# A change to a kernel

A Trainium2 kernel in raw Bass. Each change is traced through the code before it is run; then its result is given, and at the end why.

## The inputs

From the reference program:

~~~python
D_MODEL = 1024
BATCH = 1
SEQ = 256
DEPTH = 1
HEAD_DIM = 64
N_BRANCH = 4
BRANCH_WIDTH = D_MODEL // 2
SWA_HEADS = BRANCH_WIDTH // HEAD_DIM
SWA_KV_HEADS = SWA_HEADS // 4
SWA_WINDOW = 128
SWA_BLOCK = 128
CONV_CH = BRANCH_WIDTH
CONV_WIDTH = 31
FOX_HEADS = BRANCH_WIDTH // HEAD_DIM
FOX_QBLOCK = 128
FOX_FGATE_BIAS = 3.0
MOBA_HEADS = BRANCH_WIDTH // HEAD_DIM
MOBA_BLOCK = 256
MOBA_TOPK = 3
MOBA_QCHUNK = 128
D_FF = 2816
FFN_CONV_WIDTH = 3
REL_BUCKETS = 32
REL_MAX_DIST = 128
N_BIAS_HEADS = SWA_HEADS + MOBA_HEADS
EPS = 1e-6
NEG = -1e30
IN_SIZES = (
    SWA_HEADS * HEAD_DIM, SWA_KV_HEADS * HEAD_DIM, SWA_KV_HEADS * HEAD_DIM,
    2 * CONV_CH,
    FOX_HEADS * HEAD_DIM, FOX_HEADS * HEAD_DIM, FOX_HEADS * HEAD_DIM, FOX_HEADS,
    MOBA_HEADS * HEAD_DIM, MOBA_HEADS * HEAD_DIM, MOBA_HEADS * HEAD_DIM,
    N_BRANCH * D_MODEL,
)
D_IN = sum(IN_SIZES)
IN_SPLITS = tuple(int(s) for s in np.cumsum(IN_SIZES)[:-1])
CHUNK = 64
Q_BLOCK = 128
X_HEADS = 4
def setup_inputs(seed=0):
    out = dict(first_inputs(seed))
    for name, value in second_inputs(seed + 1).items():
        if name != "x":
            out[name + "_2"] = value
    return out
def setup_inputs(seed=0):
    import zlib
    import numpy as np
    out = dict(_drawn_inputs(seed))
    spreads = {}
    factors = {'sinks': 3.907,
     'lambda_k2_2': 3.256,
     'xattn_norm_g_2': 5.12,
     'mem_norm_g_2': 5.295,
     'b_gu_2': 47.185,
     'b_down_2': 54.216,
     'final_norm_g_2': 7.928,
     'ffn_norm_g_2': 6.332,
     'b_router_2': 8.0}
    for name, (base, spread) in spreads.items():
        noise = np.random.default_rng([zlib.crc32(name.encode()), seed]).standard_normal(out[name].shape)
        drawn = base * np.exp(spread * noise) if base else spread * noise
        out[name] = __import__('jax').numpy.asarray(drawn.astype(out[name].dtype))
    for name, factor in factors.items():
        out[name] = (out[name] * factor).astype(out[name].dtype)
    return out
~~~

## The kernel

This version passes the check below. Parts that the changes do not touch are left out, as marked.

~~~python
import math
from contextlib import ExitStack
import concourse.bass as bass
import numpy as np
from concourse import mybir
F32 = mybir.dt.float32
F32R = mybir.dt.float32r
I32 = mybir.dt.int32
ALU = mybir.AluOpType
ACT = mybir.ActivationFunctionType
AX = mybir.AxisListType
P = 128
S = 256
TT = S // P
D = 1024
KT = D // P
BR = D // 2
BT = BR // P
# ... lines 19 to 27 left out
EPS1, EPS2 = 1e-6, 1e-5
NEG = -1e30
DIFF_H, DIFF_V = 4, 128
# ... lines 31 to 35 left out
NE, TOPK = 32, 4
ALPHA, LIMIT = 1.702, 7.0
CAP = 64
BATCH = 4
OVER = S * TOPK // (CAP + 1)
# ... lines 41 to 46 left out
SLOT = 2048
RING = 4
HIGHS = 3
# ... lines 50 to 59 left out
    half = ROT // 2
# ... lines 61 to 115 left out
    def step(self, *name):
        self.count += self.by
        if name:
            self.at[name] = self.count
        return self.handle, self.by
# ... lines 121 to 127 left out
    def __init__(self, engine, passed=None):
        self.engine, self.passed = engine, dict(passed or {})
    def wait_ge(self, done, value):
        if self.passed.get(done, 0) < value:
            self.passed[done] = value
            self.engine.wait_ge(done.handle, value)
# ... lines 134 to 138 left out
        self.idle, self.until = list(range(8)), [[] for _ in range(8)]
    def take(self, q, name, place=0):
        b = self.idle.pop(place)
        for done, step in self.until[b]:
            q.wait_ge(*done[step])
        self.of[name] = b
    def give(self, name, *until):
        b = self.of[name]
        self.until[b] = until
        self.idle.append(b)
class Split:
    def __init__(self, hi, lo):
        self.hi, self.lo = hi, lo
    def __getitem__(self, where):
        return Split(self.hi[where], self.lo[where])
def tiles(ap, n):
    return ap.rearrange("p (n s) -> p n s", n=n)
def hybrid_moe_program(nc, a, out, const_cols):
    ctx = ExitStack()
    with ctx:
        def sem(name):
            return ctx.enter_context(nc.semaphore(name))
        pe, act, dve, pool = (Done(sem(n)) for n in ("pe_done", "act_done", "dve_done", "pool_done"))
        over_pe, over_act, over_dve = (Done(sem(n)) for n in ("over_pe_done", "over_act_done", "over_dve_done"))
        def load_sem(name):
            return Done(sem(name + "_landed"), 16)
        first_in, x_in, rest_in, rows_in, relb_in, bfg_in, sinks_in, wfc_in, lams_in, wrt_in, brt_in, pos_in = (
            load_sem(n) for n in ("first", "x", "rest", "rows", "relb", "bfg", "sinks", "wfc", "lams", "wrt", "brt", "pos"))
        diag_out, fox_in, mem_in, bias_landed, bdn_in, fg_in, out_stored = (
# ... lines 168 to 171 left out
        def at(name, col, n, parts=P, dt=F32):
# ... lines 173 to 176 left out
        CONST, COLS = 0, -(-n_const // 8) * 8
        X = COLS + 4 * P
        H = X + KT * S
        HH = H + KT * S
        RSTD = HH + KT * S
# ... lines 182 to 184 left out
        HIGH0 = RING0 + RING * SLOT
        AR = HIGH0 + HIGHS * SLOT
        AREAS = 53184 - AR
        const_sb = at("const_sb", CONST, n_const)
        cols_sb = at("cols_sb", COLS, 4 * P)
# ... lines 190 to 192 left out
        hs = Split(tiles(rounded("h_hi", HH, KT * S), KT), tiles(rounded("h_lo", H, KT * S), KT))
        rstd, mean_sb = at("rstd", RSTD, S), at("mean", RSTD + S, S)
# ... lines 195 to 197 left out
        banks = Banks()
        def bank(name):
            return bank_t[banks.of.get(name, 0)]
        sm_at = [SML]
        def small(name, n, parts=P, dt=F32):
            col = sm_at[0]
            sm_at[0] += -(-n // 8) * 8
            assert sm_at[0] <= POSI
            return at(name, col, n, parts, dt)
# ... lines 207 to 209 left out
        ident, ones = C("ident"), C("ones")
        rows = [
# ... lines 212 to 221 left out
        col_at, n_rows = {}, []
# ... lines 223 to 229 left out
        def col(name, i=0):
            return cols_sb[:, col_at[name] + i:col_at[name] + i + 1]
# ... lines 232 to 238 left out
        wrt = small("wrt", KT * NE).rearrange("p (k n) -> p k n", k=KT)
        brt = small("brt", NE)
        spare, half_b = small("spare", 1), small("half_b", 32)
        eps_col = {EPS1: small("eps1", 1), EPS2: small("eps2", 1)}
        FORGET = sm_at[0]
# ... lines 244 to 249 stand in the diff
        YT = AR + 2560
        yt = tiles(at("yt", YT, 16 * S), 16)
        GATE = YT + 16 * S
        gate = tiles(at("gate", GATE, 32 * S), 32)
        diag_const = at("diag_const", GATE, 2 * TOEP)
        QKV = GATE + 32 * S
        free = [QKV]
        def area(name, n, parts=P):
            c = free[0]
            free[0] += n
            assert free[0] <= AR + AREAS, (name, free[0] - AR - AREAS)
            return at(name, c, n, parts)
# ... lines 262 to 287 left out
        free[0] = QKV
# ... lines 289 to 293 left out
        MEM = AR + AREAS - 3 * SLOT
        MEMX, MEMT, MEMN = MEM, MEM + SLOT, MEM + 2 * SLOT
        memx = at("memx", MEMX, SLOT).rearrange("p (t d) -> p t d", t=TT)
        memt, memn = tiles(at("memt", MEMT, SLOT), KT), tiles(at("memn", MEMN, SLOT), KT)
# ... lines 298 to 302 left out
        free[0] = GATE + FT * S
# ... lines 304 to 306 left out
        free[0] = QKV
# ... lines 308 to 310 left out
        free[0] = GATE
        up, uq, uk = (tiles(area(n, BT * S), BT) for n in ("up", "uq", "uk"))
        uv = area("uv", TT * BR).rearrange("p (t n) -> p t n", t=TT)
        MIX = free[0]
        mix = tiles(area("mix", KT * S), KT)
        mix_s = Split(tiles(rounded("mix_hi", HH, KT * S), KT), tiles(rounded("mix_lo", MIX, KT * S), KT))
# ... lines 317 to 320 left out
        two = [at(f"two{i}", AR + 2 * S + i * (16 + S), 16 + S) for i in range(2)]
        rot_tmp = [at(f"rot_tmp{i}", AR + (5 + i) * S, S) for i in range(4)]
        cq, co = memt, mix
        es = [at(f"es{i}", GATE + i * 512, 512) for i in range(2)]
# ... lines 325 to 331 stand in the diff
        def expert_table(name, n=NE):
            return area(name, TT * n).rearrange("p (t n) -> p t n", t=TT)
        logit, mask, tmp, tmp2, gates_x, shift_x = (
            expert_table(n) for n in ("logit", "mask", "tie", "tie2", "gates_x", "shift_x"))
# ... lines 336 to 338 left out
        cnt, scal = area("cnt", NE), area("scal", 16)
        gates_e = area("gates_e", S)[0:NE, :]
        fg_row = at("fg_row", X - D, D)
# ... lines 342 to 352 left out
        xg = [tiles(at(f"xg{i}", c, KT * BATCH * CAP), KT) for i, c in enumerate((H, X))]
# ... lines 354 to 356 left out
        bdn = at("bdn", free[0], D)[0:NE, :]
        hbT = area("hbT", 512)
        y_hi, y_lo = rounded_area("y_hi", 512), rounded_area("y_lo", 512)
# ... lines 360 to 364 left out
        y_sb = at("y_sb", H, TT * D).rearrange("p (t d) -> p t d", t=TT)
# ... lines 366 to 368 left out
        def unit(name, transfers, split=True):
# ... lines 370 to 394 left out
        for n in MIX_ORDER:
            for half in range(2):
                w_br, cs = a["w_br"][0, n], slice(half * 512, (half + 1) * 512)
# ... lines 398 to 432 left out
        for i in range(4):
            columns(("co", i), a["w_co_2"][0], i * 256)
# ... lines 435 to 441 stand in the diff
        high_r = [rounded(f"high{i}", HIGH0 + i * SLOT, SLOT) for i in range(HIGHS)]
        slot_of = {}
# ... lines 444 to 450 left out
        def after_all(q, point):
            for d in ENDS:
                q.wait_ge(*d[point])
# ... lines 454 to 479 left out
        def tensor_program(e):
            q = Waits(e)
            def matmul(o, lhs, rhs, start, stop):
                return e.matmul(o, lhs, rhs, start=start, stop=stop, skip_group_check=True)
# ... lines 484 to 498 left out
            def sums(norm, dst, i, last=False):
                if i == 0:
                    banks.take(q, (norm, "sums"))
                b = bank((norm, "sums"))
                q.wait_ge(*sq_by(norm, i)["square", norm, i])
                for k in (2 * i, 2 * i + 1):
                    m = matmul(b[:, 0:S], ones, dst[:, k, :], k == 0, k == KT - 1)
# ... lines 506 to 516 stand in the diff
                            q.wait_ge(*ready(k))
                            m = thrice(b[:, j * S:(j + 1) * S], w[:, k, j * P:(j + 1) * P], src[:, k, :],
                                       k == 0 and j == 0, k == KT - 1)
                m.then_inc(*pe.step(*name))
                banks.give(name, until)
# ... lines 522 to 698 left out
            def add_residual(w, src, ready, norm):
                for i in range(4):
                    project((w, i), src, ready, (dve, ("residual", w, i)))
                    if i:
                        sums(norm, h, i - 1)
                sums(norm, h, 3)
# ... lines 705 to 713 left out
                w = Split(*(tiles(t, 2) for t in (parts_of(("down", i)).hi, parts_of(("down", i)).lo)))
# ... lines 715 to 826 left out
            for two_heads in ((0, 1), (2, 3)):
# ... lines 828 to 832 left out
                for head in two_heads:
                    cross_turn(head)
# ... lines 835 to 867 stand in the diff
            matmul(b[:, 0:NE], C("tri"), mask[:, 0, :], True, True)
            matmul(b[:, NE:2 * NE], C("tri"), mask[:, 1, :], True, False)
            matmul(b[:, NE:2 * NE], ones, mask[:, 0, :], False, True)
# ... lines 871 to 880 stand in the diff
                for j in range(2):
                    k = 2 * r + j
                    for i, part in enumerate((ht_hi, ht_lo)):
                        for t in range(TT):
                            q.wait_ge(*((act, dve)[i][("h_tok hi", "h_tok lo")[i], t, k // 4]))
                            m = matmul(into[:, j * S:(j + 1) * S], part[:, t, k * P:(k + 1) * P], sel[:, t, :],
                                       i == 0 and t == 0, i == 1 and t == TT - 1)
                m.then_inc(*pe.step("pick", batch, r))
# ... lines 889 to 897 left out
            def bias(n):
# ... lines 899 to 910 left out
            def turn_hidden(q, n):
                mine, acts, dves = engines_of(n)
# ... lines 913 to 920 left out
            def down(q, n, u):
                mine, acts, dves = engines_of(n)
                q.wait_ge(*acts["hbT", n])
                wv = tiles(full_of(("dn", n, u)), 2)
                q.wait_ge(*landed(("dn", n, u)))
                for kk in range(2):
                    f = 2 * u + kk
                    lhs = hbT[:, f % 4 * P + f // 4 * CAP:f % 4 * P + (f // 4 + 1) * CAP]
                    for rows_, c in sides:
                        m = matmul(b_down[rows_, :], lhs, wv[:, kk, c:c + 512], f == 0, f == KT - 1)
                m.then_inc(*mine.step("dn", n, u))
# ... lines 932 to 966 stand in the diff
                    for k in (0, 1):
                        q.wait_ge(*act["xg", n // BATCH, k // 2])
                        gate_up(q, n, k, xg[n // BATCH % 2][:, k, n % BATCH * CAP:(n % BATCH + 1) * CAP])
                if n >= 2:
                    scatter(q, n - 2)
                if 0 < n < NE:
                    rows_of(n)
                if n:
# ... lines 975 to 989 stand in the diff
            scatter(q, NE - 1)
# ... lines 991 to 1032 left out
        def sync_program(e):
# ... lines 1034 to 1045 left out
            idle = [(f"ring{i}", None) for i in range(RING)]
            def load(q, name, transfers, used_by):
                slot, until = idle.pop(0)
# ... lines 1049 to 1056 left out
            for name, transfers in units.items():
                if name == ("uq", 0):
                    idle.append(("late4", "block2"))
                    idle.append(("late5", "block2"))
# ... lines 1061 to 1066 stand in the diff
                    idle.append(("memt", (pe, ("cscores", X_H - 1))))
                load(q, name, transfers, pe)
# ... lines 1069 to 1073 left out
            def load_dn(q, n, u, src):
                load(q, ("dn", n, u), [(lambda s: tiles(s, 2), src)], engines_of(n)[0])
            for n in range(NE + 1):
# ... lines 1077 to 1084 stand in the diff
                o = Waits(e, q.passed)
                o.wait_ge(*over_dve["owners"])
                for i in range(OVER):
# ... lines 1088 to 1091 left out
                        load_dn(o, NE + i, u, w_dn[bass.ds(own, 1), u * 256:(u + 1) * 256, :]
                                .rearrange("o (k p) n -> p (o k) n", p=P))
# ... lines 1094 to 1100 stand in the diff
            q.wait_ge(*dve["relb ones"])
            e.dma_start(relb[0:BUCKETS, :], a["rel_bias"]).then_inc(*relb_in.step("relb"))
            e.dma_start(bfg, a["b_fgate"][0].rearrange("(h o) -> h o", o=1)).then_inc(*bfg_in.step("bfg"))
            e.dma_start(sinks, a["sinks"][0:1, :].broadcast_to([P, SWA_H])).then_inc(*sinks_in.step("sinks"))
            e.dma_start(wfc, w_in[:, OFF["fc"]:OFF["fc"] + FOX_H].rearrange("(k p) n -> p k n", p=P)).then_inc(*wfc_in.step("wfc"))
            for i, n in enumerate(("lambda_q1_2", "lambda_k1_2", "lambda_q2_2", "lambda_k2_2")):
                e.dma_start(lams[:, i * HD:(i + 1) * HD], a[n][0:1, :].broadcast_to([P, HD])).then_inc(*lams_in.step("lams"))
            e.dma_start(wrt, a["w_router_2"][0].rearrange("(k p) n -> p k n", p=P)).then_inc(*wrt_in.step("wrt"))
# ... lines 1109 to 1129 left out
            def split_branch(n):
                cs = slice(BT * n, BT * (n + 1))
# ... lines 1132 to 1217 left out
        def scalar_program(e):
            q = Waits(e)
            split_done = [0]
            def af(o, i, f, **k):
                return e.activation(o, i, f, **k)
            def ahead(name, more=2):
                for u in split_order[split_done[0]:split_at[name] + more + 1]:
                    split_done[0] += 1
                    hi, full = high_r[split_at[u] % HIGHS], full_of(u)
                    q.wait_ge(*landed(u))
                    if split_at[u] >= HIGHS:
                        q.wait_ge(*pe[split_order[split_at[u] - HIGHS]])
                    for half in range(2):
                        cs = slice(half * 1024, (half + 1) * 1024)
                        af(hi[:, cs], full[:, cs], ACT.Copy).then_inc(*act.step("hi", u, half))
            def sqrt_table():
                af(spare[0:1, 0:1], ones[0:1, 0:1], ACT.Sqrt).then_inc(*act.step())
            def evac(name, dst, src, step, scale=None):
                q.wait_ge(*pe[step])
                if scale is None:
                    af(dst, src, ACT.Copy).then_inc(*act.step(*name))
                else:
                    af(dst, src, ACT.Copy, scale=scale).then_inc(*act.step(*name))
            def two_of(name):
                return tiles(bank(name)[:, :], 2)
# ... lines 1243 to 1246 left out
            def root(norm, eps, over):
                q.wait_ge(*pe["sums", norm])
                q.wait_ge(*dve["eps"])
                if over:
                    q.wait_ge(*dve["h", over, 7])
                af(rstd, bank((norm, "sums"))[:, 0:S], ACT.Sqrt, bias=eps_col[eps]).then_inc(*act.step("root", norm))
# ... lines 1253 to 1309 left out
            def gates(i):
# ... lines 1311 to 1314 left out
                for j in range(2):
                    af(gate[:, 2 * i + j, :], two_of(name)[:, j, :], ACT.Tanh, bias=half_b[:, 2 * i + j:2 * i + j + 1],
                       scale=0.5).then_inc(*act.step("gz", i))
# ... lines 1318 to 1342 left out
            def round_branch(n):
                cs = slice(BT * n, BT * (n + 1))
# ... lines 1345 to 1382 left out
            af(cosine, posf, ACT.Sin, scale=0.5).then_inc(*act.step("half sine"))
            def expert_biases():
                af(owners, C("owners").rearrange("p (c n) -> p c n", c=2), ACT.Copy).then_inc(*act.step("owners"))
                q.wait_ge(*bias_landed["bias"])
                for i in range(2):
                    af(bias_r[:, i * 512:(i + 1) * 512], bias_in[i], ACT.Copy).then_inc(*act.step("bias hi", i))
# ... lines 1389 to 1396 stand in the diff
                sqrt_table()
            act.mark("ln2 start")
            add_residual("out", "ln2_g")
# ... lines 1400 to 1488 left out
            for two_heads in ((0, 1), (2, 3)):
                for head in two_heads:
# ... lines 1491 to 1494 left out
                    for t in range(TT):
                        af(es[head % 2][:, t * S:(t + 1) * S], b[:, t * S:(t + 1) * S], ACT.Exp, bias=st[:, t:t + 1],
                           accum_out=st[:, 2 + t:3 + t]).then_inc(*act.step("cexp", head))
                if two_heads[0] == 0:
                    memory_unit(7)
                for head in two_heads:
                    if head >= 2:
                        q.wait_ge(*pe["cheads", head - 2])
                    evac(("cprobs", head), ps[head % 2], bank(("cprobs", head))[:, :], ("cprobs", head))
                for head in two_heads:
                    q.wait_ge(*dve["cheads", head])
# ... lines 1506 to 1528 stand in the diff
                af(th_e, ga, ACT.Tanh, scale=ALPHA / 2).then_inc(*mine.step("tanh", n))
            def hidden(q, n):
                pes, mine, dves = engines_of(n)
                q.wait_ge(*pes["hT", n])
                af(hbT, b_down[:, :], ACT.Copy).then_inc(*mine.step("hbT", n))
            def weighted(q, n):
                pes, mine, dves = engines_of(n)
                q.wait_ge(*pes["dn", n, 3])
# ... lines 1537 to 1543 stand in the diff
                    hidden(q, n - 1)
                if n < NE:
# ... lines 1546 to 1548 left out
                if n < NE - BATCH:
                    chosen(n // BATCH + 1, n % BATCH, b_pick)
            q.wait_ge(*dve["flag"])
            with e.If(e.value_load(flag_sb[0:1, 0:1], min_val=0, max_val=S) > 0):
# ... lines 1553 to 1571 stand in the diff
            def tt(o, i, j, op):
                return e.tensor_tensor(o, i, j, op)
            def ts(o, i, s1, op1, s2=None, op2=None):
                if op2 is None:
                    return e.tensor_scalar(o, i, s1, None, op1)
                return e.tensor_scalar(o, i, s1, s2, op1, op2)
            def stt(o, i, s, j, op1, op2):
                return e.scalar_tensor_tensor(out=o, in0=i, scalar=s, in1=j, op0=op1, op1=op2)
            def own():
                q.wait_ge(*dve.last())
            def ahead(name, more=2):
                for u in split_order[split_done[0]:split_at[name] + more + 1]:
                    split_done[0] += 1
                    hi, full, lo = high_r[split_at[u] % HIGHS], full_of(u), parts_of(u).lo
                    for half in range(2):
                        cs = slice(half * 1024, (half + 1) * 1024)
                        q.wait_ge(*act["hi", u, half])
                        tt(lo[:, cs], full[:, cs], hi[:, cs], ALU.subtract).then_inc(*dve.step("lo", u, half))
            def two_of(name):
                return tiles(bank(name)[:, :], 2)
            def evac(name, dst, src, step):
                q.wait_ge(*pe[step])
                e.tensor_copy(dst, src).then_inc(*dve.step(*name))
            def squares(norm, dst, src, i, ready):
# ... lines 1596 to 1598 left out
            def apply(norm, src, dst, lo=None, steps=None):
                for k in range(KT + 2) if steps is None else steps:
                    if k == 0:
                        q.wait_ge(*act["root", norm])
                        e.reciprocal(rstd, rstd).then_inc(*dve.step("rstd", norm))
                        own()
                    if k < KT:
                        stt(dst[:, k, :], src[:, k, :], col(norm, k), rstd, ALU.mult, ALU.mult).then_inc(*dve.step("h", norm, k))
                    if lo is not None and k >= 2:
                        q.wait_ge(*act["h hi", norm, k - 2])
                        tt(lo[:, k - 2, :], dst[:, k - 2, :], hs.hi[:, k - 2, :], ALU.subtract).then_inc(
                            *dve.step("h split", norm, k - 2))
# ... lines 1611 to 1779 left out
            for i in range(2):
                own()
                tt(lprod, lams[:, 2 * i * HD:(2 * i + 1) * HD], lams[:, (2 * i + 1) * HD:(2 * i + 2) * HD], ALU.mult).then_inc(
                    *dve.step())
                own()
                e.tensor_reduce(lamv[:, i:i + 1], lprod, AX.X, ALU.add).then_inc(*dve.step("lambda sums"))
            q.wait_ge(*act["lambda exp"])
# ... lines 1787 to 1792 stand in the diff
            ts(posf, posf, C("freq"), ALU.mult).then_inc(*dve.step())
            own()
            magic = 1.5 * 2 ** 23
            ts(turns, posf, 1.0 / (2 * math.pi), ALU.mult, magic, ALU.add).then_inc(*dve.step())
            own()
            ts(turns, turns, magic, ALU.subtract).then_inc(*dve.step())
# ... lines 1799 to 1807 left out
            ts(cosine, cosine, -2.0, ALU.mult, 1.0, ALU.add).then_inc(*dve.step("cosine"))
            def add_residual(w, norm, scale=None):
                after_all(q, NORM_START[norm])
                for i in range(4):
                    xs = x[:, 2 * i:2 * i + 2, :]
                    ahead((w, i))
                    q.wait_ge(*pe[w, i])
                    if scale is None:
# ... lines 1816 to 1822 stand in the diff
            dve.mark("ff start")
            apply("ln2_g", x, h, hs.lo)
            memory_unit(1)
            after_all(q, "ff start")
            def ff_product(i):
                t = uf[i % 3]
                q.wait_ge(*act["ff tanh", i])
                stt(th_ff[i % 2], th_ff[i % 2], 1.0, t[:, 0, :], ALU.add, ALU.mult).then_inc(*dve.step())
# ... lines 1831 to 1931 left out
            for two_heads in ((0, 1), (2, 3)):
# ... lines 1933 to 1945 left out
                for head in two_heads:
                    q.wait_ge(*pe["cheads", head])
                    e.tensor_copy(co[:, 2 * head:2 * head + 2, :], two_of(("cheads", head))).then_inc(*dve.step("cheads", head))
                    q.wait_ge(*act["co hi", head])
                    tt(mix_s.lo[:, 2 * head:2 * head + 2, :], co[:, 2 * head:2 * head + 2, :], mix_s.hi[:, 2 * head:2 * head + 2, :],
# ... lines 1951 to 1957 stand in the diff
                return c.broadcast_to([P, TT, NE])
# ... lines 1959 to 1968 stand in the diff
            own()
            tt(shift_x, logit, spread(top8[:, :, 0:1]), ALU.subtract).then_inc(*dve.step("shifted"))
            tt(mask, logit, least, ALU.is_gt).then_inc(*dve.step("above"))
            tt(tmp, logit, least, ALU.is_equal).then_inc(*dve.step("ties"))
            q.wait_ge(*dve["above"])
            e.tensor_reduce(left, mask, AX.X, ALU.add).then_inc(*dve.step())
# ... lines 1975 to 1979 left out
            tt(tmp2, tmp2, spread(left), ALU.is_le).then_inc(*dve.step())
            own()
            tt(tmp, tmp2, tmp, ALU.mult).then_inc(*dve.step())
            own()
            tt(mask, mask, tmp, ALU.add).then_inc(*dve.step("mask"))
            def low_h(c):
# ... lines 1986 to 1993 stand in the diff
                    tt(sel[:, t, :].rearrange("p (e s) -> p e s", e=BATCH),
                       iota2[:, 0:CAP].rearrange("p (e s) -> p e s", e=1).broadcast_to([P, BATCH, CAP]),
                       pos_x[:, t, es].rearrange("p (e s) -> p e s", s=1).broadcast_to([P, BATCH, CAP]), ALU.is_equal).then_inc(
# ... lines 1997 to 2021 left out
            ts(gate_hi, gates_x, 0.5, ALU.mult).then_inc(*dve.step())
            own()
            e.tensor_copy(gate_rows[:, :, 0:NE], gate_hi).then_inc(*dve.step())
            stt(gate_rows[:, :, NE:2 * NE], gates_x, 0.5, gate_hi, ALU.mult, ALU.subtract).then_inc(*dve.step("gate rows"))
            b_gate, b_up, b_down, b_pick = (bank("b " + n) for n in ("gate", "up", "down", "pick"))
            evac(("gates_e",), gates_e, b_down[0:NE, 0:S], ("gates",))
# ... lines 2028 to 2034 stand in the diff
                own()
                e.tensor_reduce(gate_s[:, n % 4:n % 4 + 1], gate_junk, AX.X, ALU.add).then_inc(*dve.step("slot gate", n))
            def glu_of(q, n):
                pes, acts, mine = engines_of(n)
# ... lines 2039 to 2049 left out
            def low_y(q, n):
                pes, acts, mine = engines_of(n)
# ... lines 2052 to 2063 left out
            with e.If(e.value_load(flag_sb[0:1, 0:1], min_val=0, max_val=S) > 0):
                o = Waits(e, q.passed)
                def mine():
# ... lines 2067 to 2072 left out
                for lim in (2 * CAP, 3 * CAP):
                    mine()
                    stt(nblk, cnt, float(lim), nblk, ALU.is_gt, ALU.add).then_inc(*over_dve.step())
# ... lines 2076 to 2078 left out
                tt(T_START, T_END, nblk, ALU.subtract).then_inc(*over_dve.step())
                mine()
                ts(big, pos_x, float(CAP), ALU.is_ge).then_inc(*over_dve.step())
# ... lines 2082 to 2088 stand in the diff
                e.tensor_copy(T_TURNED, b[0:NE, :]).then_inc(*over_dve.step())
                mine()
                ts(T_OWNER, iota2[0:NE, 0:OVER], T_TURNED[:, 384:385], ALU.is_lt).then_inc(*over_dve.step())
                mine()
                stt(T_OWNER, iota2[0:NE, 0:OVER], T_TURNED[:, 256:257], T_OWNER, ALU.is_ge, ALU.mult).then_inc(*over_dve.step("owner"))
                o.wait_ge(*over_pe["owners"])
# ... lines 2095 to 2105 left out
                for i in range(OVER):
# ... lines 2107 to 2112 left out
                    if i:
                        o.wait_ge(*over_pe["gu", n - 1, 0])
                    for c in range(2):
                        rs = slice(c * CAP, (c + 1) * CAP)
                        e.tensor_copy(bias_of[0][rs, rs], T_OWNERS[rs, i:i + 1].broadcast_to([CAP, CAP])).then_inc(
                            *over_dve.step("sel", n))
                    o.wait_ge(*over_act["seT", n])
                    ts(gate_s[:, n % 4:n % 4 + 1], b[:, S:S + 1], 0.5, ALU.mult).then_inc(*over_dve.step("slot gate", n))
# ... lines 2121 to 2140 stand in the diff
        for d in (pe, act, dve, pool, over_pe, over_act, over_dve, first_in, x_in, rest_in, relb_in, bfg_in, sinks_in, wfc_in,
                  lams_in, wrt_in, brt_in, pos_in, diag_out, fox_in, mem_in, bias_landed, bdn_in, fg_in, out_stored, *rows_ins,
# ... lines 2143 to 2181 left out
~~~

## The check

Each version is built for the chip and then run in the instruction-level simulator with its race detector on. The run must end, and the outputs must be finite and agree with the reference within bounds. A version can fail by a data race, a semaphore race, a deadlock, NaN or inf, wrong values, a read of memory that it has not written, or a refusal by the build. The simulator fills memory that was never written with NaN and refuses most reads of bytes that still belong to an earlier tile.

## Change 1, to the kernel above

~~~diff
--- before.py
+++ after.py
@@ -244,6 +244,9 @@
         fz = small("forget_z", 2 * S, FOX_H)
         zz, ez = fz[:, 0:S], fz[:, S:2 * S]
         stats = [small(f"stat{i}", 6) for i in range(8)]
+        x_sq, y_sq = small("x_sq", 4 * TT).rearrange("p (t i) -> p t i", t=TT), small("y_sq", 2 * TT)
+        x_gain = small("x_gain", KT)
+        r_tok, r_out = small("r_tok", TT), small("r_out", TT)
         lamv, lprod = small("lamv", 4), small("lprod", HD)
         xin = at("xin", AR, 2 * D).rearrange("p (t d) -> p t d", t=TT)
         rows_sb = at("rows_sb", AR + 2048, 4 * P)
@@ -325,7 +328,8 @@
         ps = [at(f"ps{i}", GATE + (2 + i) * 512, 512) for i in range(2)]
         LAST_SLOT = AR + AREAS - 7 * SLOT
         free[0] = AR
-        x_tok = area("x_tok", TT * D).rearrange("p (t d) -> p t d", t=TT)
+        FIRST_SLOT = AR
+        free[0] += SLOT
         HTOK = free[0]
         ht_hi, ht_lo = (tiles(rounded(n, HTOK + i * TT * D, TT * D), TT) for i, n in enumerate(("h_tok_hi", "h_tok_lo")))
         free[0] += 2 * TT * D
@@ -435,7 +439,7 @@
         split_order = sorted(split_at, key=split_at.get)
         ring = {f"ring{i}": RING0 + i * SLOT for i in range(RING)}
         ring |= {"late4": AR + AREAS - 4 * SLOT, "late5": AR + AREAS - 5 * SLOT, "memx": MEMX, "memn": MEMN,
-                 "high0": HIGH0, "high1": HIGH0 + SLOT, "high2": HIGH0 + 2 * SLOT, "h_hi": HH, "memt": MEMT, "last0": LAST_SLOT, "last1": LAST_SLOT + SLOT}
+                 "high0": HIGH0, "high1": HIGH0 + SLOT, "high2": HIGH0 + 2 * SLOT, "h_hi": HH, "memt": MEMT, "last0": LAST_SLOT, "last1": LAST_SLOT + SLOT, "first0": FIRST_SLOT}
         slot_f = {n: at("slot_" + n, c, SLOT) for n, c in ring.items()}
         slot_r = {n: rounded("slot_" + n, c, SLOT) for n, c in ring.items()}
         slot_in = {n: Done(sem(f"slot_{n}_landed"), 16) for n in ring}
@@ -506,11 +510,13 @@
                 if i == 3:
                     m.then_inc(*pe.step("sums", norm))
                     banks.give((norm, "sums"), (act, ("root", norm)))
-            def project(name, src, ready, until, n=2):
+            def project(name, src, ready, until, n=2, between=None):
                 banks.take(q, name)
                 b = bank(name)
                 w = Split(*(tiles(t, KT) for t in (parts_of(name).hi, parts_of(name).lo)))
                 for half in range(2):
+                    if half and between is not None:
+                        between()
                     q.wait_ge(*dve["lo", name, half])
                     for j in range(n):
                         for k in range(4 * half, 4 * half + 4):
@@ -835,33 +841,37 @@
                 for head in two_heads:
                     cross_values(head)
             pe.mark("ffn start")
-            add_residual("co", mix_s, lambda k: dve["co split", k // 2], "ffn_g")
+            def turn_x(i):
+                if i == 0:
+                    for r in range(4):
+                        banks.take(q, ("y", r))
+                        y_acc.append(bank(("y", r)))
+                    banks.take(q, "router")
+                    q.wait_ge(*dve["router gains"])
+                q.wait_ge(*dve["residual", "co", i])
+                for t in range(TT):
+                    if i % 2:
+                        q.wait_ge(*act["x squares", t, i - 1])
+                    for j in range(2):
+                        k = 2 * i + j
+                        m = matmul(y_acc[2 * t + i // 2][:, k % 4 * P:(k % 4 + 1) * P], x[:, k, t * P:(t + 1) * P], ident, k % 4 == 0, False)
+                m.then_inc(*pe.step("x turned", i))
+                for k in (2 * i, 2 * i + 1):
+                    m = matmul(bank("router")[0:NE, 0:S], wrt[:, k, :], x[:, k, :], k == 0, k == KT - 1)
+                if i == 3:
+                    m.then_inc(*pe.step("router"))
+                    banks.give("router", (dve, "logits"))
+            y_acc = []
+            for i in range(4):
+                project(("co", i), mix_s, lambda k: dve["co split", k // 2], (dve, ("residual", "co", i)),
+                        between=(lambda: turn_x(i - 1)) if i else None)
             pe.mark("moe")
-            banks.take(q, "router")
+            turn_x(3)
+            q.wait_ge(*act["logit rows"])
             b = bank("router")
-            q.wait_ge(*wrt_in["wrt"])
-            for k in range(KT):
-                q.wait_ge(*dve["h", "ffn_g", k])
-                m = matmul(b[0:NE, 0:S], wrt[:, k, :], h[:, k, :], k == 0, k == KT - 1)
-            m.then_inc(*pe.step("router"))
-            banks.give("router", (dve, "logits"))
-            def turn_back(name, src, t, c, *until):
-                banks.take(q, (name, t, c))
-                for j in range(4):
-                    m = e.transpose(bank((name, t, c))[:, j * P:(j + 1) * P], src[:, 4 * c + j, t * P:(t + 1) * P], ident)
-                m.then_inc(*pe.step(name, t, c))
-                banks.give((name, t, c), *until)
-            for c in range(2):
-                for t in range(TT):
-                    turn_back("h_tok", h, t, c, (act, ("h_tok hi", t, c)), (dve, ("h_tok lo", t, c)))
-                    if c == 0 and t == 0:
-                        q.wait_ge(*act["logit rows"])
-                        for s in range(TT):
-                            m = e.transpose(b[:, S + s * NE:S + (s + 1) * NE], mean_sb[0:NE, s * P:(s + 1) * P], ident[0:NE, 0:NE])
-                        m.then_inc(*pe.step("logits turned"))
-            for t in range(TT):
-                for c in range(2):
-                    turn_back("x_tok", x, t, c, (act, ("x_tok", t, c)))
+            for s in range(TT):
+                m = e.transpose(b[:, S + s * NE:S + (s + 1) * NE], mean_sb[0:NE, s * P:(s + 1) * P], ident[0:NE, 0:NE])
+            m.then_inc(*pe.step("logits turned"))
             banks.take(q, "counts")
             b = bank("counts")
             q.wait_ge(*dve["mask"])
@@ -871,10 +881,9 @@
             matmul(b[:, 2 * NE:3 * NE], ones, mask[:, 0, :], True, False)
             matmul(b[:, 2 * NE:3 * NE], ones, mask[:, 1, :], False, True).then_inc(*pe.step("counts"))
             banks.give("counts", (dve, "counts"))
-            y_acc = []
-            for r in range(4):
-                banks.take(q, ("y", r), 3)
-                y_acc.append(bank(("y", r)))
+            for name in ("down", "pick", "gate", "up"):
+                banks.take(q, "b " + name)
+            b_gate, b_up, b_down, b_pick = (bank("b " + n) for n in ("gate", "up", "down", "pick"))
             sides = [(slice(0, CAP), 0), (slice(CAP, 2 * CAP), 512)]
             def pick(batch, r, into):
                 q.wait_ge(*dve["sel", batch])
@@ -932,35 +941,32 @@
             def scatter(q, n):
                 mine, acts, dves = engines_of(n)
                 q.wait_ge(*dves["seT", n])
-                q.wait_ge(*acts["y hi", n])
-                q.wait_ge(*dves["y lo", n])
-                for part in (y_hi, y_lo):
+                for part, done in ((y_hi, acts["y hi", n]), (y_lo, dves["y lo", n])):
+                    q.wait_ge(*done)
                     for t in range(TT):
                         for c in range(2):
                             rs = slice(c * CAP, (c + 1) * CAP)
                             m = matmul(y_acc[2 * t + c][:, :], seT[n % 2][rs, t * P:(t + 1) * P], part[rs, :], False, False)
-                m.then_inc(*mine.step("scatter", n))
-            pick(0, 0, y_acc[0])
-            pick(0, 1, y_acc[1])
-            for name in ("gate", "up", "down", "pick"):
-                banks.take(q, "b " + name)
-            b_gate, b_up, b_down, b_pick = (bank("b " + n) for n in ("gate", "up", "down", "pick"))
+                        if part is y_lo:
+                            m.then_inc(*mine.step("scatter", n, t))
+            pick(0, 0, b_down)
+            pick(0, 1, b_pick)
             def first_sums():
                 q.wait_ge(*dve["gate rows"])
+                q.wait_ge(*act["xg", 0, 2])
                 for t in range(TT):
                     m = e.transpose(b_down[0:NE, t * P:(t + 1) * P], gates_x[:, t, :], ident)
                 m.then_inc(*pe.step("gates"))
+                q.wait_ge(*act["xg", 0, 3])
                 for i, src in enumerate((pos_rows, gate_rows)):
                     for t in range(TT):
                         m = e.transpose(b_pick[0:2 * NE, i * S + t * P:i * S + (t + 1) * P], src[:, t, :], ident)
                 m.then_inc(*pe.step("expert rows"))
                 q.wait_ge(*bdn_in["bdn"])
                 q.wait_ge(*dve["gates_e"])
-                for r in range(BATCH):
-                    q.wait_ge(*act["xg", 0, r])
                 for t in range(TT):
                     for c in range(2):
-                        matmul(y_acc[2 * t + c][:, :], gates_e[:, t * P:(t + 1) * P], bdn[:, c * 512:(c + 1) * 512], True, False)
+                        matmul(y_acc[2 * t + c][:, :], gates_e[:, t * P:(t + 1) * P], bdn[:, c * 512:(c + 1) * 512], False, False)
             for n in range(NE + 1):
                 if n < NE:
                     bias(n)
@@ -975,15 +981,16 @@
                     turn_hidden(q, n - 1)
                 for k in range(2, KT):
                     if n == 0 and k in (2, 4):
-                        pick(0, k // 2 + 1, y_acc[k // 2 + 1])
+                        q.wait_ge(*act["xg", 0, k // 2 - 1])
+                        pick(0, k // 2 + 1, (b_down, b_pick)[k // 2 - 1])
                     if n == 0 and k == 6:
                         first_sums()
                         rows_of(0)
                     if n < NE:
                         q.wait_ge(*act["xg", n // BATCH, k // 2])
                         gate_up(q, n, k, xg[n // BATCH % 2][:, k, n % BATCH * CAP:(n % BATCH + 1) * CAP])
-                    if n and k >= 4:
-                        down(q, n - 1, k - 4)
+                    if n and k < 6:
+                        down(q, n - 1, k - 2)
                 if n < NE - BATCH:
                     q.wait_ge(*dve["slot gate", n])
                     pick(n // BATCH + 1, n % BATCH, b_pick)
@@ -1061,6 +1068,7 @@
                 if name == ("cq", 0):
                     idle.append(("last0", (pe, ("dheads", DIFF_H - 1))))
                     idle.append(("last1", (pe, ("dheads", DIFF_H - 1))))
+                    idle.append(("first0", (dve, ("dheads normed", DIFF_H - 1))))
                 if name == ("co", 0):
                     idle.append(("memx", (pe, ("memory end",))))
                     idle.append(("memn", (pe, ("memory end",))))
@@ -1077,8 +1085,8 @@
                 for k in range(KT):
                     if n < NE:
                         load_gu(q, n, k, w_gu[n, k * P:(k + 1) * P, :])
-                    if n and k >= 4:
-                        u = k - 4
+                    if n and 2 <= k < 6:
+                        u = k - 2
                         load_dn(q, n - 1, u, w_dn[n - 1, u * 256:(u + 1) * 256, :].rearrange("(k p) n -> p k n", p=P))
             q.wait_ge(*dve["flag"])
             with e.If(e.value_load(flag_sb[0:1, 0:1], min_val=0, max_val=S) > 0):
@@ -1094,7 +1102,9 @@
             outv = out[0].rearrange("(t p) d -> p t d", p=P)
             for t in range(TT):
                 q.wait_ge(*dve["out", t])
-                e.dma_start(outv[:, t, :], y_sb[:, t, :]).then_inc(*out_stored.step("out", t))
+                e.dma_start(outv[:, t, 0:512], y_sb[:, t, 0:512]).then_inc(*out_stored.step("out", t))
+                q.wait_ge(*act["out", t])
+                e.dma_start(outv[:, t, 512:D], y_sb[:, t, 512:D]).then_inc(*out_stored.step("out", t))
             q.wait_ge(*out_stored["out", 1])
         def gpsimd_program(e):
             q = Waits(e)
@@ -1389,8 +1399,6 @@
             def add_residual(w, norm):
                 after_all(q, NORM_START[norm])
                 for i in range(4):
-                    if i == 1 and norm == "ffn_g":
-                        expert_biases()
                     ahead((w, i))
                     if i % 2:
                         squares(norm, h, x, i, dve["residual", w, i])
@@ -1506,23 +1514,41 @@
                     af(mix_s.hi[:, 2 * head:2 * head + 2, :], co[:, 2 * head:2 * head + 2, :], ACT.Copy).then_inc(
                         *act.step("co hi", head))
             act.mark("ffn start")
-            add_residual("co", "ffn_g")
-            root("ffn_g", EPS2, "xattn_g")
+            after_all(q, "ffn start")
+            def square_x(i):
+                q.wait_ge(*pe["x turned", i])
+                for t in range(TT):
+                    cs = slice(i % 2 * S, (i % 2 + 1) * S)
+                    af(h[:, 2 * i + t, :], bank(("y", 2 * t + i // 2))[:, cs], ACT.Square, scale=D ** -0.5,
+                       accum_out=x_sq[:, t, i:i + 1]).then_inc(*act.step("x squares", t, i))
+            for i in range(4):
+                if i == 1:
+                    expert_biases()
+                if i == 2:
+                    sqrt_table()
+                ahead(("co", i))
+                if i:
+                    square_x(i - 1)
             act.mark("moe")
             after_all(q, "moe")
+            square_x(3)
             evac(("logit rows",), mean_sb[0:NE, :], bank("router")[0:NE, 0:S], ("router",))
+            q.wait_ge(*dve["x squares summed"])
+            af(r_tok, r_tok, ACT.Sqrt, bias=eps_col[EPS2]).then_inc(*act.step("x root"))
+            q.wait_ge(*dve["token scale"])
             for c in range(2):
                 for t in range(TT):
-                    evac(("h_tok hi", t, c), ht_hi[:, t, c * 512:(c + 1) * 512], bank(("h_tok", t, c))[:, :], ("h_tok", t, c))
-            for t in range(TT):
-                for c in range(2):
-                    evac(("x_tok", t, c), x_tok[:, t, c * 512:(c + 1) * 512], bank(("x_tok", t, c))[:, :], ("x_tok", t, c))
+                    af(ht_hi[:, t, c * 512:(c + 1) * 512], bank(("y", 2 * t + c))[:, :], ACT.Copy, scale=r_tok[:, t:t + 1]).then_inc(
+                        *act.step("h_tok hi", t, c))
             q.wait_ge(*dve["shifted"])
             af(gates_x, shift_x, ACT.Exp).then_inc(*act.step("gates exp"))
             b_gate, b_up, b_down, b_pick = (bank("b " + n) for n in ("gate", "up", "down", "pick"))
             def chosen(batch, r, src):
                 q.wait_ge(*pe["pick", batch, r])
-                af(xg[batch % 2][:, 2 * r:2 * r + 2, :], tiles(src[:, :], 2), ACT.Copy).then_inc(*act.step("xg", batch, r))
+                for j in range(2):
+                    k = 2 * r + j
+                    af(xg[batch % 2][:, k, :], src[:, j * S:(j + 1) * S], ACT.Copy, scale=x_gain[:, k:k + 1]).then_inc(
+                        *act.step("xg", batch, r))
             def tanh(q, n):
                 pes, mine, dves = engines_of(n)
                 q.wait_ge(*dves["gate in", n])
@@ -1537,7 +1563,7 @@
                 q.wait_ge(*dves["slot gate", n])
                 af(y_hi, b_down[:, :], ACT.Copy, scale=gate_s[:, n % 4:n % 4 + 1]).then_inc(*mine.step("y hi", n))
             for r in range(BATCH):
-                chosen(0, r, bank(("y", r)))
+                chosen(0, r, (b_down, b_pick)[r % 2])
             evac(("expert rows",), rows_e, b_pick[0:2 * NE, :], ("expert rows",))
             for n in range(NE + 1):
                 if n:
@@ -1553,19 +1579,30 @@
                 o = Waits(e, q.passed)
                 for n in range(NE, NE + OVER):
                     o.wait_ge(*over_pe["pick", n])
-                    af(xg[0][:, :, 0:CAP], tiles(b_pick[:, :], KT), ACT.Copy).then_inc(*over_act.step("xg", n))
+                    for k in range(KT):
+                        af(xg[0][:, k, 0:CAP], b_pick[:, k * CAP:(k + 1) * CAP], ACT.Copy, scale=x_gain[:, k:k + 1]).then_inc(
+                            *over_act.step("xg", n))
                     o.wait_ge(*over_pe["selT", n])
                     af(seT[n % 2], b_pick[:, 0:S], ACT.Copy).then_inc(*over_act.step("seT", n))
                     tanh(o, n)
                     hidden(o, n)
                     weighted(o, n)
+                o.wait_ge(*over_pe["scatter", NE + OVER - 1, TT - 1])
+            sqrt_table()
             for t in range(TT):
-                q.wait_ge(*dve["sum", t])
-                af(y_sb[:, t, :], x_tok[:, t, :], ACT.Square, accum_out=scal[:, 8 + t:9 + t], scale=D ** -0.5).then_inc(
-                    *act.step("out squares", t))
+                q.wait_ge(*pe["scatter", NE - 1, t])
+                for c in range(2):
+                    if c:
+                        q.wait_ge(*dve["gained", t, c])
+                    i = 2 * t + c
+                    af(x[:, 2 * i:2 * i + 2, :], two_of(("y", i)), ACT.Square, accum_out=y_sq[:, i:i + 1], scale=D ** -0.5).then_inc(
+                        *act.step("out squares", t, c))
             for t in range(TT):
-                q.wait_ge(*act["out squares", t])
-                af(scal[:, 8 + t:9 + t], scal[:, 8 + t:9 + t], ACT.Sqrt, bias=eps_col[EPS2]).then_inc(*act.step("out root", t))
+                q.wait_ge(*dve["out squares", t])
+                af(r_out[:, t:t + 1], r_out[:, t:t + 1], ACT.Sqrt, bias=eps_col[EPS2]).then_inc(*act.step("out root", t))
+            for t in range(TT):
+                q.wait_ge(*dve["out scale", t])
+                af(y_sb[:, t, 512:D], y_sb[:, t, 512:D], ACT.Copy, scale=r_out[:, t:t + 1]).then_inc(*act.step("out", t))
         def vector_program(e):
             q = Waits(e)
             split_done = [0]
@@ -1787,6 +1824,11 @@
             tt(lamv[:, 2:3], lamv[:, 0:1], lamv[:, 1:2], ALU.subtract).then_inc(*dve.step())
             own()
             ts(lamv[:, 2:3], lamv[:, 2:3], LAM_INIT, ALU.add).then_inc(*dve.step("lambda"))
+            q.wait_ge(*wrt_in["wrt"])
+            e.tensor_copy(x_gain, cols_sb[:, col_at["ffn_g"]:col_at["ffn_g"] + KT]).then_inc(*dve.step())
+            own()
+            tt(wrt, wrt, x_gain.rearrange("p (k o) -> p k o", o=1).broadcast_to([P, KT, NE]), ALU.mult).then_inc(
+                *dve.step("router gains"))
             q.wait_ge(*pos_in["pos"])
             e.tensor_copy(posf, pos_i).then_inc(*dve.step())
             own()
@@ -1816,7 +1858,7 @@
                         tt(xs, two_of((w, i)), xs, ALU.add).then_inc(*dve.step("residual", w, i))
                     else:
                         stt(xs, two_of((w, i)), scale, xs, ALU.mult, ALU.add).then_inc(*dve.step("residual", w, i))
-                    if i % 2 == 0:
+                    if i % 2 == 0 and norm != "ffn_g":
                         squares(norm, h, x, i, dve["residual", w, i])
             dve.mark("ln2 start")
             add_residual("out", "ln2_g", 0.5)
@@ -1951,7 +1993,6 @@
                        ALU.subtract).then_inc(*dve.step("co split", head))
             dve.mark("ffn start")
             add_residual("co", "ffn_g")
-            apply("ffn_g", x, h)
             dve.mark("moe")
             after_all(q, "moe")
             def spread(c):
@@ -1959,10 +2000,16 @@
             per_token = scal[:, 0:3 * TT].rearrange("p (n t o) -> p n t o", n=3, o=1)
             left, total = per_token[:, 0, :, :], per_token[:, 2, :, :]
             least = spread(top8[:, :, TOPK - 1:TOPK])
+            q.wait_ge(*act["x squares", TT - 1, 3])
+            e.tensor_reduce(r_tok, x_sq, AX.X, ALU.add).then_inc(*dve.step("x squares summed"))
+            q.wait_ge(*act["x root"])
+            e.reciprocal(r_tok, r_tok).then_inc(*dve.step("token scale"))
+            own()
             q.wait_ge(*pe["logits turned"])
             q.wait_ge(*brt_in["brt"])
-            tt(logit, bank("router")[:, S:S + TT * NE].rearrange("p (t n) -> p t n", t=TT),
-               brt.rearrange("p (o n) -> p o n", o=1).broadcast_to([P, TT, NE]), ALU.add).then_inc(*dve.step("logits"))
+            for t in range(TT):
+                stt(logit[:, t, :], bank("router")[:, S + t * NE:S + (t + 1) * NE], r_tok[:, t:t + 1], brt, ALU.mult,
+                    ALU.add).then_inc(*dve.step("logits"))
             own()
             for t in range(TT):
                 e.max(top8[:, t, :], logit[:, t, :]).then_inc(*dve.step())
@@ -1986,8 +2033,8 @@
                 for t in range(TT):
                     part = slice(c * 512, (c + 1) * 512)
                     q.wait_ge(*act["h_tok hi", t, c])
-                    tt(ht_lo[:, t, part], bank(("h_tok", t, c))[:, :], ht_hi[:, t, part], ALU.subtract).then_inc(
-                        *dve.step("h_tok lo", t, c))
+                    stt(ht_lo[:, t, part], bank(("y", 2 * t + c))[:, :], r_tok[:, t:t + 1], ht_hi[:, t, part], ALU.mult,
+                        ALU.subtract).then_inc(*dve.step("h_tok lo", t, c))
             def select(batch):
                 es = slice(batch * BATCH, (batch + 1) * BATCH)
                 for t in range(TT):
@@ -2028,7 +2075,7 @@
             def places(n):
                 q.wait_ge(*pe["rows", n])
                 if n >= 2:
-                    q.wait_ge(*pe["scatter", n - 2])
+                    q.wait_ge(*pe["scatter", n - 2, TT - 1])
                 ts(seT[n % 2], b_pick[:, 0:S], C("slot"), ALU.is_equal).then_inc(*dve.step("seT", n))
                 own()
                 tt(gate_junk, b_pick[:, S:2 * S], seT[n % 2], ALU.mult).then_inc(*dve.step())
@@ -2082,7 +2129,7 @@
                 stt(T, T_START.rearrange("p (o n) -> p o n", o=1).broadcast_to([P, TT, NE]), float(CAP), pos_x, ALU.mult,
                     ALU.add).then_inc(*over_dve.step())
                 mine()
-                o.wait_ge(*pe["scatter", NE - 1])
+                o.wait_ge(*pe["scatter", NE - 1, TT - 1])
                 stt(T, T, 1.0 - CAP, big, ALU.add, ALU.mult).then_inc(*over_dve.step("table"))
                 b = bank("b pick")
                 o.wait_ge(*over_pe["table"])
@@ -2121,20 +2168,23 @@
                     over_dve.mark("seT", n)
                     glu_of(o, n)
                     low_y(o, n)
-                o.wait_ge(*over_pe["scatter", NE + OVER - 1])
-            q.wait_ge(*pe["scatter", NE - 1])
-            for t in range(TT):
-                for c in range(2):
-                    cs = slice(c * 512, (c + 1) * 512)
-                    q.wait_ge(*act["x_tok", t, c])
-                    tt(x_tok[:, t, cs], bank(("y", 2 * t + c))[:, :], x_tok[:, t, cs], ALU.add).then_inc(*dve.step("sum", t))
+                o.wait_ge(*over_pe["scatter", NE + OVER - 1, TT - 1])
             q.wait_ge(*fg_in["fg"])
             for t in range(TT):
-                r = scal[:, 8 + t:9 + t]
+                q.wait_ge(*pe["scatter", NE - 1, t])
+                for c in (1, 0):
+                    if c == 0:
+                        q.wait_ge(*act["out squares", t, 0])
+                    cs = slice(c * 512, (c + 1) * 512)
+                    tt(y_sb[:, t, cs], bank(("y", 2 * t + c))[:, :], fg_row[:, cs], ALU.mult).then_inc(*dve.step("gained", t, c))
+                q.wait_ge(*act["out squares", t, 1])
+                tt(r_out[:, t:t + 1], y_sq[:, 2 * t:2 * t + 1], y_sq[:, 2 * t + 1:2 * t + 2], ALU.add).then_inc(
+                    *dve.step("out squares", t))
+            for t in range(TT):
                 q.wait_ge(*act["out root", t])
-                e.reciprocal(r, r).then_inc(*dve.step())
+                e.reciprocal(r_out[:, t:t + 1], r_out[:, t:t + 1]).then_inc(*dve.step("out scale", t))
                 own()
-                stt(y_sb[:, t, :], x_tok[:, t, :], r, fg_row, ALU.mult, ALU.mult).then_inc(*dve.step("out", t))
+                ts(y_sb[:, t, 0:512], y_sb[:, t, 0:512], r_out[:, t:t + 1], ALU.mult).then_inc(*dve.step("out", t))
         for p, blank in ((tensor_program, pe), (sync_program, None), (gpsimd_program, pool), (scalar_program, act),
                          (vector_program, dve)):
             p(Blank())
~~~

### Trace

1. Hunks in order.
- Smalls `x_sq`, `y_sq`, `x_gain`, `r_tok`, `r_out`: 5 x 8 = 40 columns.
- `x_tok` becomes ring slot `first0` at AR, SLOT = 2048 columns, as TT*D was; HTOK is unmoved.
- `project` gains `between`.
- PE: `turn_x` puts x into the y banks and runs the router on raw x. The h and x turn-backs go. "b" banks are taken earlier, and picks of batch 0 use `b_down`/`b_pick`.
- `scatter` steps per t; `bdn` sums use start=False; `down` runs at k = 2..5.
- Sync: `first0`, dn load order, half-row stores.
- ACT: `square_x`, scaled `h_tok hi`, gains in `chosen`, final squares and scale.
- DVE: `x_gain`, gained `wrt`, no `apply("ffn_g")`, `r_tok`, logits by stt, final gain and scale.

2. Banks. In `project(("co", 1))` one bank is held when `turn_x(0)` takes y0..y3 and router: six of eight. The base later holds four y plus four b banks, so nothing else is held for good. co 2 and co 3 rotate through the remaining three. After `turn_x(3)` those three are idle and router is appended, making four. "counts" takes and returns one, then down, pick, gate, up take exactly four. `take` waits on each `until`; router's is dve "logits". No pop on an empty list.

3. Could `turn_x` destroy partial banks? `matmul(y_acc[2 * t + i // 2][:, k % 4 * P:...], x..., ident, k % 4 == 0, False)`: for t=0, k=0 starts bank y0 and clears its bits; k=1,2,3 fall on other columns with bits clear and overwrite. k=4 starts y1. The Trainium skill's PSUM page says a first_mm clears bits of the whole bank, not data, and that matches this use. Later `bdn` sums use start=False and add to x. Picks no longer touch y banks, so no later start clears them.

4. PE against ACT on a y bank. `turn_x(1)` writes columns 256..511 of y0 and y2 after `act["x squares", t, 0]`. `turn_x(2)` goes to y1, y3 while ACT reads y0, y2. `turn_x(3)` waits on squares (t, 2). `square_x(i)` waits on "x turned", attached to the last matmul of the block. Columns i%2*S match k%4*P for k=2i. Ordered by bank.

5. Is there a cycle in the co phase? co 1 half 1 on PE needs "residual co 0" from DVE, which needs pe co 0 and the lo splits, which need ACT's hi up to co 2. ACT at i=1 splits co 3 after pe co 0, then does `square_x(0)`, needing "x turned 0". PE `turn_x(1)` inside co 2 needs that square. `turn_x(2)` in co 3 is even and needs no square. ACT marks "moe" after `square_x(2)`, and pe marks before `turn_x(3)`, so `after_all` does not wait on `square_x(3)`. The lambda's `i` is called in its own iteration. No cycle.

6. `wrt` and `x_gain`. DVE waits `wrt_in`, copies the column block, `own()`, multiplies in place, steps "router gains"; PE waits for it. The evacuation into `cols_sb` is left out, but the read stands late, after the lambda work. `fg_row` at X-D later covers `cols_sb`, and the copy in `x_gain` keeps the gains. Whether a left-out buffer at FORGET reaches these columns cannot be seen.

7. Norm arithmetic. `x_sq` is [P, 2, 4]; its reduce over X gives two sums of (x/sqrt(D))^2. ACT takes the root with eps, DVE the reciprocal, "token scale". Router rows are x·(g*w), turned, then stt gives r_tok*z + brt. in0 is PSUM, in1 SBUF: one PSUM tensor, legal. `ht_hi` is r_tok*x without g; `chosen` multiplies by `x_gain[:, k]`, with partitions being features of chunk k. Overflow does the same with CAP columns. The algebra agrees.

8. h_tok against banks. ACT reads y(2t+c); DVE `low_h` waits on that exact ("h_tok hi", t, c), so two engines do not share a bank. PE's next write there, `bdn`, comes after picks 2 and 3, which waited on h_tok lo with c=1. Closed.

9. H as scratch. ACT's squares write h, later `chosen` writes xg[0] on the same bytes. Between them ACT waits "token scale" (which waits squares (1,3)) and pe "pick"; completion is carried by semaphores. xg[1] lies on X; its first writer follows PE's x reads through a pick.

10. n=0 picks. pick 0 into b_down, 1 into b_pick; k=2 waits xg(0,0), then pick 2 into b_down; k=4 waits xg(0,1), then pick 3 into b_pick. ACT's order r=0..3 agrees. `first_sums` waits xg(0,2) before writing b_down and xg(0,3) before b_pick. "xg" steps twice per r, so the lookup holds the later count.

11. `down` early. Iteration n: gate_up 0,1; scatter(n-2); rows; turn_hidden(n-1); then down u=0..3 at k=2..5. scatter(n-2) has waited y hi and y lo of n-2, so b_down is free; `down` waits hbT. Sync's order gu(k), dn(k-2) equals PE's consumption, also at n=NE. scatter(n-2) precedes the downs of n-1, so y_hi/y_lo are not overwritten early. For the middle trip n=16 the same order holds.

12. `first0`. Columns AR..AR+2047 hold early scratch (`two`, most of `rot_tmp`) and formerly `x_tok`. It is idle only after (dve, "dheads normed", 3); that step is in left-out lines. After it no printed access touches AR below HTOK, and a wait on DVE's heads does not depend on units loaded from cq on, as far as the printed lines show.

13. The end. scatter (31, 0) fires after y_lo on banks y0, y1; matmuls complete in program order by the skill's TensorE page, so y_hi is in too. PE still writes y2, y3 only. ACT squares bank 2t first, DVE gains 2t+1 first; then ACT waits ("gained", t, 1) and DVE waits ("out squares", t, 0). They swap without meeting. When overflow runs, both engines wait on its last scatter inside If.

14. y_sb sits on xg[0], last read by experts 24..27 or overflow, before those waits. ACT's junk goes to x, i.e. xg[1], after scatter 31, which follows all gate_up reads. `r_out`: DVE add, ACT root, DVE reciprocal, `own()`, halves scaled by DVE and ACT after "out scale". The two stores wait on their own writers; the final wait covers all four increments.

15. Renamed waits: `places`, "table", and both overflow ends carry TT-1. Removed steps (x_tok, "sum", ffn_g root) have no printed waiter left.

16. Weighing: no fault was found in the printed lines. The riskiest new access is the final pair of reads of one y bank by ACT and DVE, closed by `q.wait_ge(*dve["gained", t, c])` and `q.wait_ge(*act["out squares", t, 0])`. Residual doubt lies in FORGET and "dheads normed". The forecast is a pass.

Verdict before the run: it passes the check (chance of passing: 77 in 100).

### Result

The version passed the check. It also gave the right result on a Trainium2 chip.

## Why change 1 passed

A near version failed with a data race:

~~~text
RaceCondition: Single-core race (core 0)
WRITE(fg_row_194) without proper synchronization with prior op READ(cols_sb_50) which is Activation instruction #668, but this WRITE is only synchronized with Activation instructions through #665. The current op is SDMA packets on SWDGE queue 0 (qPoolDynamic) engines 0,1,2,3,4,5,6,7,8,9,10,11,12,13,14,15 (#55 on engine 0).
Prior Instruction I-4049 : ACT Activation wait:S[pe_done]>=493 out=[dt.float32@xg0_204_set+512:[[2048, 128], [1, 256]]] in=[dt.float32@bank2_set:[[512, 128], [1, 256]], 0, dt.float32@cols_sb_50_set+242:[[512, 128], [1, 1]], 0] func=ActivationFunctionType.Copy  update:S[act_done]++1
[cut]
~~~

From that version to this one (the hunks that bear on the fault; one other is left out):

~~~diff
--- before.py
+++ after.py
@@ -246,4 +246,5 @@
         stats = [small(f"stat{i}", 6) for i in range(8)]
         x_sq, y_sq = small("x_sq", 4 * TT).rearrange("p (t i) -> p t i", t=TT), small("y_sq", 2 * TT)
+        x_gain = small("x_gain", KT)
         r_tok, r_out = small("r_tok", TT), small("r_out", TT)
         lamv, lprod = small("lamv", 4), small("lprod", HD)
@@ -1547,5 +1548,5 @@
                 for j in range(2):
                     k = 2 * r + j
-                    af(xg[batch % 2][:, k, :], src[:, j * S:(j + 1) * S], ACT.Copy, scale=col("ffn_g", k)).then_inc(
+                    af(xg[batch % 2][:, k, :], src[:, j * S:(j + 1) * S], ACT.Copy, scale=x_gain[:, k:k + 1]).then_inc(
                         *act.step("xg", batch, r))
             def tanh(q, n):
@@ -1580,5 +1581,5 @@
                     o.wait_ge(*over_pe["pick", n])
                     for k in range(KT):
-                        af(xg[0][:, k, 0:CAP], b_pick[:, k * CAP:(k + 1) * CAP], ACT.Copy, scale=col("ffn_g", k)).then_inc(
+                        af(xg[0][:, k, 0:CAP], b_pick[:, k * CAP:(k + 1) * CAP], ACT.Copy, scale=x_gain[:, k:k + 1]).then_inc(
                             *over_act.step("xg", n))
                     o.wait_ge(*over_pe["selT", n])
@@ -1825,6 +1826,7 @@
             ts(lamv[:, 2:3], lamv[:, 2:3], LAM_INIT, ALU.add).then_inc(*dve.step("lambda"))
             q.wait_ge(*wrt_in["wrt"])
-            g0 = col_at["ffn_g"]
-            tt(wrt, wrt, cols_sb[:, g0:g0 + KT].rearrange("p (k o) -> p k o", o=1).broadcast_to([P, KT, NE]), ALU.mult).then_inc(
+            e.tensor_copy(x_gain, cols_sb[:, col_at["ffn_g"]:col_at["ffn_g"] + KT]).then_inc(*dve.step())
+            own()
+            tt(wrt, wrt, x_gain.rearrange("p (k o) -> p k o", o=1).broadcast_to([P, KT, NE]), ALU.mult).then_inc(
                 *dve.step("router gains"))
             q.wait_ge(*pos_in["pos"])
~~~

The easiest place to break is the router norm gain, which lives in `cols_sb`. `fg_row = at("fg_row", X - D, D)` with `X = COLS + 4 * P` runs from COLS - 512 to COLS + 512, so the load of the final gain overwrites all 512 columns of `cols_sb`. Any gain used late must be out of there first.

`e.tensor_copy(x_gain, cols_sb[:, col_at["ffn_g"]:col_at["ffn_g"] + KT])` does that on DVE, with `own()` before the first use. `chosen` and the overflow branch then scale by `x_gain[:, k:k + 1]`, in a small buffer of its own.

The near version scaled by `col("ffn_g", k)`. The message names that read: ACT Copy #668 reads `bank2`, takes its scale from `cols_sb_50` at column 242 and writes `xg0` at +512. That offset is k = 2, so r = 1, j = 0 of a batch that uses `xg[0]`. The `fg_row` DMA on the Pool queue was ordered after ACT only through #665. Its wait stands in left-out lines. The overflow read has the same fault by its lines, but the message does not show it.

The rule comes from the code's addresses and the message: a DMA write must be ordered after the last read of the bytes that it covers.

The trace in hindsight. The forecast was right. Step 6 decided it: "`fg_row` at X-D later covers `cols_sb`, and the copy in `x_gain` keeps the gains". It did not say what order the load has against ACT's batch picks, which is what the near version lacked. Step 16 ranked the shared y banks as the riskiest access instead; those waits do hold, but the near version's run broke at the place of step 6.

Recounts agree: 40 new small columns, six of eight banks in the second co projection, experts 24..27 as last readers of xg[0]. Steps 6 and 12 left open what lies at `FORGET` and what "dheads normed" covers, both in left-out lines; the simulator pass settles them for the check, and the chip run gave the right result.

To carry over. When a change moves the use of a gain column to a later point, compare that buffer's address range with every later buffer laid over it, and check that the overwriting DMA waits for the new last read or that the value was copied out first.
